# Moving the second mixer's Strassen weight-form sums (`weight_sums`) from the vector engine to GpSimd

A Trainium2 kernel in raw Bass, reviewed for correctness before it was run.

## The reference

~~~python
import math
import jax, jax.numpy as jnp
from jax import lax
import numpy as np
D_MODEL = 1024
BATCH = 1
SEQ = 512
DEPTH = 2
CHUNK = 64
EPS = 1e-6
N_EVEN = (DEPTH + 1) // 2
N_ODD = DEPTH // 2
A_WIDTH = 512
A_BLOCKS = 8
A_BLOCK = A_WIDTH // A_BLOCKS
CONV_WIDTH = 4
RG_C = 8.0
B_HEADS = 8
B_HEAD_DIM = 64
B_WIDTH = B_HEADS * B_HEAD_DIM
LEFT_CHUNKS = 8
BAND = LEFT_CHUNKS + 1
REL_CLIP = 256
AB_IN = 2 * A_WIDTH + 3 * B_WIDTH
AB_MIX = A_WIDTH + B_WIDTH
C_HEADS = 8
C_DK = 128
C_DV = 128
C_WIDTH = C_HEADS * C_DK
C_IN = 2 * C_HEADS * C_DK + 2 * C_HEADS * C_DV
N_GROUPS = 4
EXPERTS_PER_GROUP = 8
N_EXPERTS = N_GROUPS * EXPERTS_PER_GROUP
TOP_K = 2
D_EXPERT = 512
MOE_BLOCK = 128
kernel_name = "hybrid_rglru_chunkattn_hgrn2_hmoe"
def rms_norm(x, g):
    xf = x.astype(jnp.float32)
    y = xf * lax.rsqrt(jnp.mean(xf * xf, axis=-1, keepdims=True) + EPS)
    return (y * g.astype(jnp.float32)).astype(x.dtype)
def causal_depthwise_conv(x, w, b):
    S = x.shape[1]
    xp = jnp.pad(x, ((0, 0), (CONV_WIDTH - 1, 0), (0, 0)))
    y = b
    for j in range(CONV_WIDTH):
        y = y + w[j] * xp[:, j:j + S]
    return y
def rg_lru(x, w_a, b_a, w_x, b_x, lam):
    B_, S, _ = x.shape
    xb = x.reshape(B_, S, A_BLOCKS, A_BLOCK)
    r = jax.nn.sigmoid((jnp.einsum('bsnc,ncd->bsnd', xb, w_a).reshape(B_, S, A_WIDTH) + b_a).astype(jnp.float32))
    i = jax.nn.sigmoid((jnp.einsum('bsnc,ncd->bsnd', xb, w_x).reshape(B_, S, A_WIDTH) + b_x).astype(jnp.float32))
    log_a = RG_C * r * jax.nn.log_sigmoid(lam.astype(jnp.float32))
    a = jnp.exp(log_a)
    u = jnp.sqrt(-jnp.expm1(2.0 * log_a)) * (i * x.astype(jnp.float32))
    def combine(left, right):
        a1, b1 = left
        a2, b2 = right
        return a1 * a2, a2 * b1 + b2
    _, h = lax.associative_scan(combine, (a, u), axis=1)
    return h.astype(x.dtype)
def chunked_rel_attention(q, k, v, rel_bias):
    B_, S = q.shape[:2]
    NC = S // CHUNK
    qc = q.reshape(B_, NC, CHUNK, B_HEADS, B_HEAD_DIM)
    band_idx = jnp.arange(NC)[:, None] + jnp.arange(BAND)[None, :]
    def gather_band(t):
        tc = t.reshape(B_, NC, CHUNK, B_HEADS, B_HEAD_DIM)
        tp = jnp.pad(tc, ((0, 0), (LEFT_CHUNKS, 0), (0, 0), (0, 0), (0, 0)))
        return tp[:, band_idx].reshape(B_, NC, BAND * CHUNK, B_HEADS, B_HEAD_DIM)
    kb = gather_band(k)
    vb = gather_band(v)
    qpos = jnp.arange(CHUNK)
    kpos = ((jnp.arange(BAND)[:, None] - LEFT_CHUNKS) * CHUNK + jnp.arange(CHUNK)[None, :]).reshape(-1)
    rel = jnp.clip(qpos[:, None] - kpos[None, :], -REL_CLIP, REL_CLIP) + REL_CLIP
    bias = rel_bias[:, rel].astype(jnp.float32)
    valid = (jnp.arange(NC)[:, None] - LEFT_CHUNKS + jnp.arange(BAND)[None, :]) >= 0
    valid = jnp.repeat(valid, CHUNK, axis=1)
    s = jnp.einsum('bcihd,bckhd->bchik', qc, kb, preferred_element_type=jnp.float32) * (B_HEAD_DIM ** -0.5)
    s = s + bias[None, None]
    s = jnp.where(valid[None, :, None, None, :], s, -1e30)
    p = jax.nn.softmax(s, axis=-1)
    o = jnp.einsum('bchik,bckhd->bcihd', p.astype(v.dtype), vb)
    return o.reshape(B_, S, B_WIDTH)
def mixer_ab(h, w_in, conv_w, conv_b, w_a, b_a, w_x, b_x, lam, rel_bias, w_out):
    B_, S = h.shape[:2]
    z = h @ w_in
    xa, ga, q, k, v = jnp.split(z, [A_WIDTH, 2 * A_WIDTH, 2 * A_WIDTH + B_WIDTH, 2 * A_WIDTH + 2 * B_WIDTH], axis=-1)
    ya = rg_lru(causal_depthwise_conv(xa, conv_w, conv_b), w_a, b_a, w_x, b_x, lam) * jax.nn.gelu(ga)
    hs = (B_, S, B_HEADS, B_HEAD_DIM)
    yb = chunked_rel_attention(q.reshape(hs), k.reshape(hs), v.reshape(hs), rel_bias)
    return jnp.concatenate([ya, yb], axis=-1) @ w_out
def hgrn2_mixer(h, w_in, lb, norm_g, w_out):
    B_, S = h.shape[:2]
    NC = S // CHUNK
    f32 = jnp.float32
    z = h @ w_in
    q, fz, i, g = jnp.split(z, [C_HEADS * C_DK, 2 * C_HEADS * C_DK, 2 * C_HEADS * C_DK + C_HEADS * C_DV], axis=-1)
    lbf = lb.astype(f32)
    f = lbf + (1.0 - lbf) * jax.nn.sigmoid(fz.astype(f32))
    log_f = jnp.log(f)
    kk = 1.0 - f
    q = jax.nn.silu(q.astype(f32))
    def heads(t, d):
        return t.astype(f32).reshape(B_, NC, CHUNK, C_HEADS, d).transpose(1, 0, 3, 2, 4)
    qc, kc, lfc, vc = heads(q, C_DK), heads(kk, C_DK), heads(log_f, C_DK), heads(i, C_DV)
    causal = jnp.tril(jnp.ones((CHUNK, CHUNK), dtype=bool))
    def step(state, inp):
        qj, kj, lfj, vj = inp
        b = jnp.cumsum(lfj, axis=-2)
        diff = b[..., :, None, :] - b[..., None, :, :]
        decay = jnp.exp(jnp.where(causal[:, :, None], diff, -jnp.inf))
        attn = jnp.einsum('bhtk,bhsk,bhtsk->bhts', qj, kj, decay)
        o = jnp.einsum('bhts,bhsv->bhtv', attn, vj) + jnp.einsum('bhtk,bhkv->bhtv', qj * jnp.exp(b), state)
        b_last = b[..., -1:, :]
        new_state = jnp.exp(b_last[..., 0, :])[..., None] * state + jnp.einsum('bhsk,bhsv->bhkv', kj * jnp.exp(b_last - b), vj)
        return new_state, o
    s0 = jnp.zeros((B_, C_HEADS, C_DK, C_DV), f32)
    _, o = lax.scan(step, s0, (qc, kc, lfc, vc))
    o = o.transpose(1, 0, 3, 2, 4).reshape(B_, S, C_HEADS, C_DV)
    o = o * lax.rsqrt(jnp.mean(o * o, axis=-1, keepdims=True) + EPS)
    o = o.reshape(B_, S, C_HEADS * C_DV) * norm_g.astype(f32) * jax.nn.silu(g.astype(f32))
    return o.astype(h.dtype) @ w_out
def hier_moe(h, router_group, router_expert, w_gate, w_up, w_down):
    B_, S, D = h.shape
    T = B_ * S
    f32 = jnp.float32
    xt = h.reshape(T, D)
    g_prob = jax.nn.softmax(jnp.dot(xt, router_group, preferred_element_type=f32), axis=-1)
    g_gate, g_idx = lax.top_k(g_prob, 1)
    e_logits = jnp.dot(xt, router_expert, preferred_element_type=f32).reshape(T, N_GROUPS, EXPERTS_PER_GROUP)
    e_sel = e_logits[jnp.arange(T), g_idx[:, 0]]
    e_val, e_idx = lax.top_k(e_sel, TOP_K)
    gate = g_gate * jax.nn.softmax(e_val, axis=-1)
    expert = g_idx * EXPERTS_PER_GROUP + e_idx
    A = T * TOP_K
    e_flat = expert.reshape(A)
    w_flat = gate.reshape(A)
    tok_flat = jnp.repeat(jnp.arange(T, dtype=jnp.int32), TOP_K)
    order = jnp.argsort(e_flat)
    e_sorted = e_flat[order]
    counts = jnp.bincount(e_flat, length=N_EXPERTS)
    padded = (counts + MOE_BLOCK - 1) // MOE_BLOCK * MOE_BLOCK
    pad_end = jnp.cumsum(padded)
    pad_start = pad_end - padded
    start = jnp.cumsum(counts) - counts
    dest = pad_start[e_sorted] + (jnp.arange(A) - start[e_sorted])
    n_blocks = -(-(A + N_EXPERTS * (MOE_BLOCK - 1)) // MOE_BLOCK)
    P = n_blocks * MOE_BLOCK
    slot_tok = jnp.full((P,), T, dtype=jnp.int32).at[dest].set(tok_flat[order])
    slot_w = jnp.zeros((P,), f32).at[dest].set(w_flat[order])
    block_expert = jnp.minimum(jnp.searchsorted(pad_end, jnp.arange(n_blocks) * MOE_BLOCK, side='right'), N_EXPERTS - 1)
    x_pad = jnp.concatenate([xt, jnp.zeros((1, D), xt.dtype)], axis=0)
    def expert_block(args):
        toks, e = args
        xb = x_pad[toks]
        hb = jax.nn.silu(xb @ w_gate[e]) * (xb @ w_up[e])
        return hb @ w_down[e]
    y_blocks = lax.map(expert_block, (slot_tok.reshape(n_blocks, MOE_BLOCK), block_expert))
    y = jax.ops.segment_sum(y_blocks.reshape(P, D).astype(f32) * slot_w[:, None], slot_tok, num_segments=T + 1)[:T]
    return y.astype(h.dtype).reshape(B_, S, D)
def setup_inputs(seed: int = 0) -> dict:
    key = jax.random.key(seed)
    ks = jax.random.split(key, 24)
    def nrm(k, shape, scale):
        return jax.random.normal(k, shape, jnp.float32) * scale
    u = jax.random.uniform(ks[11], (N_EVEN, A_WIDTH), jnp.float32, minval=0.9, maxval=0.999)
    log_a = jnp.log(u) / RG_C
    rg_lambda = log_a - jnp.log(-jnp.expm1(log_a))
    return {
        "x": nrm(ks[0], (BATCH, SEQ, D_MODEL), 1.0),
        "norm_mix_g": 1.0 + nrm(ks[1], (DEPTH, D_MODEL), 0.02),
        "norm_ffn_g": 1.0 + nrm(ks[2], (DEPTH, D_MODEL), 0.02),
        "norm_final_g": 1.0 + nrm(ks[3], (D_MODEL,), 0.02),
        "ab_w_in": nrm(ks[4], (N_EVEN, D_MODEL, AB_IN), D_MODEL ** -0.5),
        "ab_conv_w": nrm(ks[5], (N_EVEN, CONV_WIDTH, A_WIDTH), CONV_WIDTH ** -0.5),
        "ab_conv_b": nrm(ks[6], (N_EVEN, A_WIDTH), 0.01),
        "rg_w_a": nrm(ks[7], (N_EVEN, A_BLOCKS, A_BLOCK, A_BLOCK), A_BLOCK ** -0.5),
        "rg_b_a": nrm(ks[8], (N_EVEN, A_WIDTH), 0.01),
        "rg_w_x": nrm(ks[9], (N_EVEN, A_BLOCKS, A_BLOCK, A_BLOCK), A_BLOCK ** -0.5),
        "rg_b_x": nrm(ks[10], (N_EVEN, A_WIDTH), 0.01),
        "rg_lambda": rg_lambda,
        "attn_rel_bias": nrm(ks[12], (N_EVEN, B_HEADS, 2 * REL_CLIP + 1), 0.1),
        "ab_w_out": nrm(ks[13], (N_EVEN, AB_MIX, D_MODEL), AB_MIX ** -0.5),
        "c_w_in": nrm(ks[14], (N_ODD, D_MODEL, C_IN), D_MODEL ** -0.5),
        "c_lb_logits": nrm(ks[15], (N_ODD + 1, C_WIDTH), 0.5),
        "c_norm_g": 1.0 + nrm(ks[16], (N_ODD, C_HEADS * C_DV), 0.02),
        "c_w_out": nrm(ks[17], (N_ODD, C_HEADS * C_DV, D_MODEL), (C_HEADS * C_DV) ** -0.5),
        "moe_router_group": nrm(ks[18], (DEPTH, D_MODEL, N_GROUPS), D_MODEL ** -0.5),
        "moe_router_expert": nrm(ks[19], (DEPTH, D_MODEL, N_EXPERTS), D_MODEL ** -0.5),
        "moe_w_gate": nrm(ks[20], (DEPTH, N_EXPERTS, D_MODEL, D_EXPERT), D_MODEL ** -0.5),
        "moe_w_up": nrm(ks[21], (DEPTH, N_EXPERTS, D_MODEL, D_EXPERT), D_MODEL ** -0.5),
        "moe_w_down": nrm(ks[22], (DEPTH, N_EXPERTS, D_EXPERT, D_MODEL), D_EXPERT ** -0.5),
    }
def reference(x, norm_mix_g, norm_ffn_g, norm_final_g, ab_w_in, ab_conv_w, ab_conv_b, rg_w_a, rg_b_a, rg_w_x, rg_b_x, rg_lambda, attn_rel_bias, ab_w_out, c_w_in, c_lb_logits, c_norm_g, c_w_out, moe_router_group, moe_router_expert, moe_w_gate, moe_w_up, moe_w_down):
    lb_all = jnp.cumsum(jax.nn.softmax(c_lb_logits.astype(jnp.float32), axis=0), axis=0)
    h = x
    for layer in range(DEPTH):
        j = layer // 2
        hn = rms_norm(h, norm_mix_g[layer])
        if layer % 2 == 0:
            mix = mixer_ab(hn, ab_w_in[j], ab_conv_w[j], ab_conv_b[j], rg_w_a[j], rg_b_a[j], rg_w_x[j], rg_b_x[j], rg_lambda[j], attn_rel_bias[j], ab_w_out[j])
        else:
            mix = hgrn2_mixer(hn, c_w_in[j], lb_all[j], c_norm_g[j], c_w_out[j])
        h = h + mix
        h = h + hier_moe(rms_norm(h, norm_ffn_g[layer]), moe_router_group[layer], moe_router_expert[layer], moe_w_gate[layer], moe_w_up[layer], moe_w_down[layer])
    return rms_norm(h, norm_final_g)
_drawn_inputs = setup_inputs
def setup_inputs(seed=0):
    import zlib
    import numpy as np
    out = dict(_drawn_inputs(seed))
    spreads = {}
    factors = {'norm_final_g': 8.991, 'rg_b_a': 22.563, 'rg_b_x': 5.039, 'c_norm_g': 3.296}
    for name, (base, spread) in spreads.items():
        noise = np.random.default_rng([zlib.crc32(name.encode()), seed]).standard_normal(out[name].shape)
        drawn = base * np.exp(spread * noise) if base else spread * noise
        out[name] = __import__('jax').numpy.asarray(drawn.astype(out[name].dtype))
    for name, factor in factors.items():
        out[name] = (out[name] * factor).astype(out[name].dtype)
    return out
~~~

## The kernel before

This version passed the check below.

Parts that the change does not touch are left out, as marked.

~~~python
from contextlib import ExitStack
import math
import numpy as np
import concourse.bass as bass
from concourse import mybir
ALU = mybir.AluOpType
ACT = mybir.ActivationFunctionType
AX = mybir.AxisListType
F32 = mybir.dt.float32
U32 = mybir.dt.uint32
I32 = mybir.dt.int32
P = 128
D = 1024
T = 512
NT = T // P
NC = D // P
EPS = 1e-6
HEADS_B = 8
AW = 512
CONV = 4
CLIP = 256
HEADS_C = 8
LEVELS = 7
NG, NPG = 4, 8
NE = NG * NPG
F = 512
FC = F // P
CAP = 56
ROW = 64
BURST = 4
BLOCKS = -(-T // CAP)
LATE = 4
NS = NE - LATE
NK = NE - 2
PICK = 2
PB = 2
CB = NC // PB
OFF = float(1 << 20)
SLOTS, SLOT = 9, 8 * 512
EXPERT_SLOTS = ((3, 4, 5), (6, 7, 1), (2, 0, 8))
HALVES = ((NE - 2, 0), (NE - 2, 1), (NE - 1, 0), (NE - 1, 1), (NE - 1, 2))
GELU_A, GELU_B = 0.044715, 0.7978845608028654
H2 = T // 2
KH = NC // 2
UNITS = 8
UNIT_OF = {"xa": 0, "ga": 2, "q": 4, "k": 6}
W_SLOT, V_SLOT = (1, 2, 6, 0, 1, 2, 0, 1), 0
BEFORE = {4: 0, 5: 1, 6: 3, 7: 4}
COLS = [("mix_g", 2 * NC), ("ffn_g", 2 * NC), ("conv_w", 4 * CONV), ("conv_b", 4), ("b_a", 4), ("b_x", 4),
# ... lines 50 to 64 left out
def trunk(nc, x, cols, final_g, ab_w_in, rg_w_a, rg_w_x, bias_rev, ab_w_out, c_w_in, c_w_out, router,
          w_gate, w_up, w_down, out):
    with ExitStack() as ctx:
        def sb(name, shape, dt=F32):
            return ctx.enter_context(nc.sbuf_tensor("sb_" + name, shape, dt))
        def sem(name):
            return ctx.enter_context(nc.semaphore(name))
# ... lines 72 to 109 left out
        y_d = [nc.dram_tensor(f"expert_rows{l}", [2 * T, D], F32).ap() for l in range(2)]
        bias_d = nc.dram_tensor("bias_rows", [HEADS_B, 640], F32).ap()
        ps = [ctx.enter_context(nc.psum_tensor(f"ps{b}", [P, 512], F32)) for b in range(8)]
# ... lines 113 to 143 left out
        def w_new(u, i):
            return ring[:, W_SLOT[u], 2048 + 512 * i:2560 + 512 * i].rearrange("p (c n) -> p c n", c=KH)
        def w_form(u, form):
            raw = w_raw(u)
            return {"11": raw[:, 0:KH, 0:P], "22": raw[:, KH:NC, P:2 * P], "5": raw[:, KH:NC, 0:P],
# ... lines 149 to 246 left out
        NA = HEADS_B // 2 * NT
        FIRST = (6, 0)
        def moe_bank(l, k):
            return (FIRST[l] + k) % 8
        ADD_BANKS = ((0, 1), (2, 6), (3, 5), (4, 7))
# ... lines 252 to 349 left out
        def by_partition(w):
            return w.rearrange("a (p c) n -> (a p) (c n)", p=P)
        def head_form(H, form):
            if form in ("1", "6", "7"):
                return m1["w_sums"][:, H % 2, ("1", "6", "7").index(form), :].rearrange("p (c n) -> p c n", c=KH)
# ... lines 355 to 365 left out
        def _(sp):
            for t in range(NT):
                sp.dma_start(xs[:, t, :], x[0, t * P:(t + 1) * P, :]).then_inc(x_in[t], 16)
            def unit_load(u):
                sp.dma_start(w_raw(u), ab_w_in[0][:, u * 256:(u + 1) * 256].rearrange("(c p) n -> p c n", p=P)
                             ).then_inc(ring_in[W_SLOT[u]], 16)
            def out_load(nb):
                s, _ = w0_in[UNITS + nb]
                sp.dma_start(wblock(s, NC), ab_w_out[0][:, nb * 512:(nb + 1) * 512].rearrange("(c p) n -> p c n", p=P)
                             ).then_inc(ring_in[s], 16)
            for i in range(4):
                sp.dma_start(wblock(V_SLOT, NC)[:, 2 * i:2 * i + 2, :],
# ... lines 378 to 421 left out
            for nb in range(2):
                wait_drained(sp, ("Y2", UNITS - 3 + nb))
                out_load(nb)
            for hd in range(4, HEADS_B):
                strip(hd)
            def weight_load(l, e, part):
                w, (s, _) = (w_gate, w_up, w_down)[part], e_in[l * NE + e][part]
                sp.dma_start(ring[:, s, :], by_partition(w[l, e:e + 1])).then_inc(ring_in[s], 16)
            def half_load(l, e, part, half):
                w, (s, _), n = (w_gate, w_up, w_down)[part], e_in[l * NE + e][part], SLOT // 2
                sp.dma_start(ring[:, s, half * n:(half + 1) * n],
                             by_partition(w[l, e:e + 1])[:, half * n:(half + 1) * n]
                             ).then_inc(half_in[e, part] if half == 0 and (e, part) in HALVES else ring_in[s], 16)
            def moe_loads(l):
                if l == 0:
# ... lines 437 to 443 left out
                else:
                    wait_full(sp, ("qg_Y2", HEADS_C - 1))
                    weight_load(l, 0, 0)
                    weight_load(l, 0, 1)
# ... lines 448 to 460 left out
                def piece(e, lo, hi):
                    for part in range(2):
                        w, (s, _) = (w_gate, w_up)[part], e_in[l * NE + e][part]
                        sp.dma_start(ring[:, s, lo * 512:hi * 512], by_partition(w[l, e:e + 1])[:, lo * 512:hi * 512]
                                     ).then_inc(ring_in[s], 16)
                sp.wait_ge(gu_half, 4 * l + 1)
                piece(3, 0, 2)
# ... lines 468 to 527 left out
            for i, (s, _) in enumerate(w1_in):
# ... lines 529 to 532 left out
                if i >= 3:
                    wait_full(sp, ("c", i - 3, 2))
                    wait_full(sp, ("qg_Y2", i - 3))
                if i < HEADS_C:
                    sp.dma_start(ring[:, s, :], c_w_in[i]).then_inc(ring_in[s], 16)
                else:
                    nb = i - HEADS_C
                    sp.dma_start(wblock(s, NC), c_w_out[0][:, nb * 512:(nb + 1) * 512]
                                 .rearrange("(c p) n -> p c n", p=P)).then_inc(ring_in[s], 16)
            moe_loads(1)
            more_loads(1)
# ... lines 544 to 549 left out
        def _(pe):
# ... lines 551 to 572 left out
            def out_part(l, block, y, t, nb, c):
                s, k = block
                job = ("out", l, t, nb)
                if c == 0:
                    pe.wait_ge(ring_in[s], 16 * k)
                    opens(job)
                mm = nc.tensor.matmul(bank(job)[:], y[:, c, t * P:(t + 1) * P], wblock(s, NC)[:, c, :],
# ... lines 580 to 677 left out
            def unit_main(u, first=True, rest=True):
                if first:
                    s, k = w0_in[u]
                    pe.wait_ge(ring_in[s], 16 * k)
                    X = opens(("X", u))
                    pe.wait_ge(forms_ready, 5 * u + 2)
                    product(X[:, 0:H2], u, "5", "22", True, False)
                    pe.wait_ge(forms_ready, 5 * u + 4)
                    fills(product(X[:, H2:T], u, "2", "11", False, True), ("X", u))
                if rest:
                    if u == 0:
                        pe.wait_ge(x_formed, 5)
                    Y = opens(("Y", u))
                    product(Y[:, 0:H2], u, "11", "3", True, False)
                    fills(product(Y[:, H2:T], u, "22", "4", False, True), ("Y", u))
                    Z = opens(("Z", u))
                    pe.wait_ge(forms_ready, 5 * u + 5)
                    fills(product(Z[:, 0:H2], u, "1", "1", True, True), ("Z", u))
            def unit_late(u):
                Y = opens(("Y2", u))
# ... lines 698 to 710 left out
            def scores(n):
# ... lines 712 to 715 left out
                N = (i + 1) * P
# ... lines 717 to 822 left out
            def first_gate_up(l):
                for e in range(2):
                    for s, k in e_in[l * NE + e][0:2]:
                        pe.wait_ge(ring_in[s], 16 * k)
                    opens(("gu", l, e))
                    for b in range(4):
# ... lines 829 to 839 left out
            def out_rows(l, e):
                s, k = e_in[l * NE + e][2]
                pe.wait_ge(ring_in[s], 16 * k)
                wait_drained(pe, ("ht", l, e))
                opens(("dn", l, e))
                fills(down(l, EXPERT_SLOTS[e % 3]), ("dn", l, e))
            def expert(l, e):
                g, q = e // PICK, e % PICK
                if e >= 2:
                    three = EXPERT_SLOTS[e % 3]
                    for s, k in e_in[l * NE + e][0:2]:
                        pe.wait_ge(ring_in[s], 16 * k)
                    opens(("gu", l, e))
                    if q == 0:
# ... lines 854 to 868 left out
            def last_gate_up(l, e, cs):
                for part in range(2):
                    if cs[0] == 0 and (e, part) in HALVES:
                        pe.wait_ge(half_in[e, part], 16 * (l + 1))
                    else:
                        s, k = e_in[l * NE + e][part]
                        pe.wait_ge(ring_in[s], 16 * k)
                if cs[0] == 0:
                    opens(("gu", l, e))
# ... lines 878 to 885 left out
            def last_down(l, e, cs):
                if cs[0] == 0 and (e, 2) in HALVES:
                    pe.wait_ge(half_in[e, 2], 16 * (l + 1))
                else:
                    s, k = e_in[l * NE + e][2]
                    pe.wait_ge(ring_in[s], 16 * k)
                if cs[0] == 0:
                    wait_drained(pe, ("ht", l, e))
# ... lines 894 to 1002 left out
            def proj1(H, k):
                s, n = w1_in[H]
                if k == 0:
                    pe.wait_ge(ring_in[s], 16 * n)
                w = ring[:, s, :].rearrange("p (c k n) -> p c k n", c=NC, k=4)
                dst = opens(("c", H, k))
# ... lines 1009 to 1020 left out
            def query_gate(H, k):
                done = 5 * UNITS + 5 * H
                if k == 0:
                    pe.wait_ge(forms_ready, done + 4)
                    X = opens(("qg_X", H))
                    head_product(X[:, 0:H2], H, "5", "22", True, False)
# ... lines 1027 to 1029 left out
                    Y = opens(("qg_Y", H))
                    head_product(Y[:, 0:H2], H, "11", "3", True, False)
                    fills(head_product(Y[:, H2:T], H, "22", "4", False, True), ("qg_Y", H))
                else:
                    if H == 0:
                        pe.wait_ge(x_formed, 10)
                    pe.wait_ge(forms_ready, done + 5)
                    Z = opens(("qg_Z", H))
                    fills(head_product(Z[:, 0:H2], H, "1", "1", True, True), ("qg_Z", H))
                    Y = opens(("qg_Y2", H))
                    head_product(Y[:, 0:H2], H, "6", "6", False, False, True)
                    fills(head_product(Y[:, H2:T], H, "7", "7", False, True, True), ("qg_Y2", H))
            def level(H, L):
                if L == 0:
# ... lines 1044 to 1089 left out
            turn_rows(2, (1,))
            s, n = w1_in[0]
            pe.wait_ge(ring_in[s], 16 * n)
            opens(("c", 0, 2))
            for t in range(NT):
# ... lines 1095 to 1102 left out
            for H in range(1, HEADS_C + 2):
                for k in range(4):
# ... lines 1105 to 1108 left out
                    if k == 0 and H == HEADS_C + 1:
                        pe.wait_ge(y_ready, HEADS_C - 1)
                        for t in range(NT):
                            out_part(1, w1_in[8], m1["y"], t, 0, HEADS_C - 2)
                    if k == 0 and H >= 2:
                        head_out(H - 2)
                    if k == 1 and H == HEADS_C + 1:
                        for c in range(3):
                            out_part(1, w1_in[9], m1["y"], 0, 1, c)
                    if k == 1 and H >= 2:
                        head_sum(H - 2)
                    if H == HEADS_C:
                        pe.wait_ge(y_ready, HEADS_C - 2)
                        for c in range(HEADS_C - 2):
                            out_part(1, w1_in[8], m1["y"], k, 0, c)
                    if 1 <= H <= HEADS_C:
                        level(H - 1, 2 * k)
# ... lines 1126 to 1130 left out
            for c in range(3, HEADS_C - 1):
                out_part(1, w1_in[9], m1["y"], 0, 1, c)
            pe.wait_ge(y_ready, HEADS_C)
            out_proj(1, w1_in[8:10], m1["y"], ([HEADS_C - 1] * NT, [HEADS_C - 1, 0, 0, 0]))
            moe(1)
        @block.scalar
        def _(act):
            A = nc.scalar.activation
# ... lines 1139 to 1251 left out
            for n in range(NA + 1):
                if n < NA:
                    N = (n % NT + 1) * P
# ... lines 1255 to 1259 left out
                if n >= 1:
                    q = n - 1
                    N = (q % NT + 1) * P
# ... lines 1263 to 1328 left out
            for H in range(HEADS_C + 2):
                new, G, O = H < HEADS_C, H - 1, H - 2
                core, outp = 0 <= G < HEADS_C, O >= 0
                if core:
                    exp_level(G, 1)
                    exp_level(G, 2)
# ... lines 1335 to 1347 left out
                if outp:
# ... lines 1349 to 1351 left out
                    A(m1["sq"], bank(("o", O))[:], ACT.Square).then_inc(osq_ready, 1)
                if core:
                    exp_level(G, 3)
                    exp_level(G, 4)
# ... lines 1356 to 1365 left out
                if outp:
# ... lines 1367 to 1371 left out
                    A(m1["rs"], m1["rs"], ACT.Exp, scale=-0.5).then_inc(rs_ready, 1)
                if core:
                    wait_full(act, ("khT", G))
                    if G > 0:
# ... lines 1376 to 1378 left out
                    exp_level(G, 6)
                if core:
                    exp_level(G, 7)
                if new:
                    wait_drained(act, ("qg_Y2", H))
                    if H >= 2:
                        act.wait_ge(qk_ready, (H - 1) * LEVELS)
# ... lines 1386 to 1394 left out
        def _(pool):
# ... lines 1396 to 1436 left out
            def unit_forms(u):
                slot, n = w0_in[u]
                pool.wait_ge(ring_in[slot], 16 * n)
                if u in BEFORE:
                    wait_full(pool, ("Y2", BEFORE[u]))
                f = lambda form: w_form(u, form)
                g.tensor_tensor(f("7"), f("5"), f("22"), ALU.add).then_inc(forms_ready, 1)
                pool.wait_ge(forms_ready, 5 * u + 1)
                g.tensor_tensor(f("5"), f("5"), f("11"), ALU.add).then_inc(forms_ready, 1)
                g.tensor_tensor(f("6"), f("2"), f("11"), ALU.add).then_inc(forms_ready, 1)
                pool.wait_ge(forms_ready, 5 * u + 3)
                g.tensor_tensor(f("2"), f("2"), f("22"), ALU.add).then_inc(forms_ready, 1)
                g.tensor_tensor(f("1"), f("11"), f("22"), ALU.subtract).then_inc(forms_ready, 1)
            for u in range(UNITS):
                unit_forms(u)
            def scatter_rows(l, j, idx):
# ... lines 1453 to 1465 left out
                pool.sem_inc(ov_done, 1)
            def more_blocks(l):
                pool.wait_ge(flag_ready, l + 1)
                more = pool.value_load(flag[0:1, l:l + 1], min_val=0, max_val=1)
                o, per_e = ov[l], BLOCKS - 1
                with pool.If(more > 0):
                    pool.wait_ge(o["pe"], 1)
                    pool.wait_ge(o["tab"], 2 * per_e)
                    with pool.Fori(0, NE) as e:
                        with pool.Fori(0, per_e) as b:
                            n = e * per_e + b
                            g.tensor_copy(si[:], rio[:, bass.ds(b * NE + e, 1)]).then_inc(o["idx"], 1)
                            pool.wait_ge(o["idx"], n + 1)
                            pool.wait_ge(o["dve"], n * 4 + 4)
                            scatter_rows(l, 0, si[:, 0:1]).then_inc(o["scatter"], 16)
                            pool.wait_ge(o["scatter"], n * 16 + 16)
                            pool.sem_inc(moving, 1)
            moe(0)
            def mix_level(G, L):
                m = P >> L
                nb = T // (2 * m)
                view = lambda t: t.rearrange("p (a b) -> p a b", a=nb)
                e, qk = view(m1["e"][:, L % 2, :]), view(m1["qk"][:, L % 2, :])
                q, kk = view(m1["q"][:, G % 2, :]), view(m1["kk"][:, G % 2, :])
                pool.wait_ge(e_exp, G * LEVELS + L)
                if L == 1:
                    pool.wait_ge(silu_ready, head_silus(G, 1))
                    pool.wait_ge(kk_ready, G + 1)
                if L >= 3:
                    wait_full(pool, ("lev", G, L - 2))
                elif G > 0:
                    wait_full(pool, ("lev", G - 1, L + 4 if L == 2 else 7))
                g.tensor_tensor(qk[:, :, 0:m], kk[:, :, 0:m], e[:, :, 0:m], ALU.mult)
                g.tensor_tensor(qk[:, :, m:2 * m], q[:, :, m:2 * m], e[:, :, m:2 * m], ALU.mult
                                ).then_inc(qk_ready, 1)
            for H in range(HEADS_C + 1):
                new, G = H < HEADS_C, H - 1
                core = G >= 0
                if core:
                    mix_level(G, 1)
                    mix_level(G, 2)
                    pool.wait_ge(dl_exp, G + 1)
                    g.tensor_tensor(m1["dl"], m1["dl"],
                                    m1["kk"][:, G % 2, 0:3 * P].rearrange("p (a b) -> p a b", a=3), ALU.mult
                                    ).then_inc(kh_ready, 1)
                if new:
                    pool.wait_ge(f_ready, H + 1)
                    if H >= 2:
                        wait_full(pool, ("lev", H - 2, 0))
                    g.tensor_scalar(m1["kk"][:, H % 2, :], m1["f"], -1.0, 1.0, ALU.mult, ALU.add).then_inc(kk_ready, 1)
                if core:
                    for L in (3, 4):
                        mix_level(G, L)
                    pool.wait_ge(eb_ready, G + 1)
                    if G >= 2:
                        wait_full(pool, ("o", G - 2))
                    g.tensor_tensor(m1["qe"][:, G % 2, :], m1["q"][:, G % 2, :], m1["eb"], ALU.mult
                                    ).then_inc(qe_ready, 1)
                    for L in (5, 6, 7):
                        mix_level(G, L)
                if new:
                    pool.wait_ge(silu_ready, head_silus(H, 2))
                    g.tensor_scalar(m1["sg"][:, H % 2, :], m1["sg"][:, H % 2, :], at["norm_g"][:, H:H + 1], None,
                                    ALU.mult).then_inc(sgg_ready, 1)
            moe(1)
            pool.wait_ge(final_in, 16)
            wait_full(pool, ("gu", 1, NS + 1))
            g.tensor_copy(fin_c.rearrange("p (c q) -> p c q", c=NC), chunked(fin_g)).then_inc(fin_ready, 1)
        @block.vector
        def _(dve):
            v = nc.vector
            st = Steps(dve, dve_step)
            def norm_col(n, t):
                dve.wait_ge(std_ready, n * NT + t + 1)
                v.reciprocal(rstd[:, n, t:t + 1], std[:, n, t:t + 1]).then_inc(rstd_ready, 1)
            def norm_rows(n, t):
                dve.wait_ge(rstd_ready, n * NT + t + 1)
                src, dst = xs[:, t, :], xh[:, t, :]
                if n == 2:
# ... lines 1545 to 1564 left out
            def choose(l, t):
# ... lines 1566 to 1570 left out
                M0, M1, M, S = (hx[k][:, t, :] for k in ("M0", "M1", "M", "S"))
                col = lambda i: top[:, i, t:t + 1]
                st.then(v.tensor_reduce(col(0), lg, AX.X, ALU.max))
                st.then(v.scalar_tensor_tensor(out=g4, in0=lg, scalar=col(0), in1=gkey[:], op0=ALU.is_equal,
# ... lines 1575 to 1577 left out
                st.then(v.tensor_tensor(em.rearrange("p (g k) -> p g k", g=NG), le,
                                        pen.unsqueeze(2).broadcast_to([P, NG, NPG]), ALU.add))
                drains(v.tensor_scalar(ex[:, t, 0:NG], lg, col(0), None, ALU.subtract), job)
                for k, dst in ((0, M0), (1, M1)):
                    st.then(v.tensor_reduce(col(2 + k), em, AX.X, ALU.max))
# ... lines 1583 to 1591 left out
                v.tensor_scalar(M1, key, col(4), None, ALU.is_equal)
                v.tensor_tensor(ex[:, t, NG:NG + 1], col(3), col(2), ALU.subtract)
                dve.wait_ge(one_hot, l * NT + t + 1)
                if t == 0:
# ... lines 1596 to 1645 left out
            B21, B22 = xT[:, KH:NC, 0:H2], xT[:, KH:NC, H2:T]
            v.scalar_tensor_tensor(out=m0["x6"], in0=B11, scalar=-1.0, in1=B12, op0=ALU.mult, op1=ALU.subtract
                                   ).then_inc(x_formed, 1)
            v.scalar_tensor_tensor(out=m0["x7"], in0=B21, scalar=-1.0, in1=B22, op0=ALU.mult, op1=ALU.subtract
                                   ).then_inc(x_formed, 1)
            v.tensor_tensor(m0["x1"], B11, B22, ALU.add).then_inc(x_formed, 1)
# ... lines 1652 to 1657 left out
            st.then(v.tensor_tensor(lb[:], at["lb0"], at["lb1"], ALU.max))
            v.tensor_tensor(lbt[:, 0, :], at["lb0"], lb[:], ALU.subtract).then_inc(lb_in, 1)
            v.tensor_tensor(lbt[:, 1, :], at["lb1"], lb[:], ALU.subtract).then_inc(lb_in, 1)
            dve.wait_ge(rtab_in, 16)
            v.tensor_copy(m0["rtab"][0:HEADS_B, 0:255], m0["rtab"][0:HEADS_B, 255:256].broadcast_to([HEADS_B, 255])
# ... lines 1663 to 1665 left out
            dve.wait_ge(x_formed, 3)
            v.tensor_tensor(B12, B12, B22, ALU.subtract).then_inc(x_formed, 1)
            v.tensor_tensor(B21, B21, B11, ALU.subtract).then_inc(x_formed, 1)
            dve.wait_ge(lam_exp, 1)
            st.then(v.tensor_scalar(w, u, 2.0, None, ALU.add))
# ... lines 1671 to 1678 left out
            st.then(v.tensor_scalar(w, lam, 0.0, 0.5, ALU.min, ALU.mult))
            st.then(v.tensor_tensor(acc, w, acc, ALU.subtract))
            v.tensor_scalar(cl[:, 0, :], acc, 16.0, None, ALU.mult).then_inc(cl_ready, 1)
            v.tensor_scalar(cl[:, 1, :], acc, -16.0, None, ALU.mult).then_inc(cl_ready, 1)
# ... lines 1683 to 1707 left out
            def unit_rest(u):
# ... lines 1709 to 1712 left out
                v.scalar_tensor_tensor(out=m0["u"][:, 0, :], in0=bank(job)[:, 0:H2], scalar=-sc,
                                       in1=kept_sums(u)[:, 1, :], op0=ALU.mult, op1=ALU.subtract).then_inc(u_made, 1)
                ins = v.scalar_tensor_tensor(out=m0["u"][:, 1, :], in0=bank(job)[:, 0:H2], scalar=sc,
                                             in1=kept_sums(u)[:, 0, :], op0=ALU.mult, op1=ALU.subtract)
                drains(ins, job)
            def unit_ends(u):
# ... lines 1719 to 1782 left out
            for n in range(NA + 3):
# ... lines 1784 to 1797 left out
                if 1 <= n <= NA:
                    q = n - 1
                    N = (q % NT + 1) * P
# ... lines 1801 to 2003 left out
            def final_rows(t, first):
                n = slice(first, NC)
                wide = lambda row: row.rearrange("p (c q) -> p c q", c=NC)[:, n, :]
                norm_col(4, t)
                dve.wait_ge(rstd_ready, 4 * NT + t + 1)
# ... lines 2009 to 2046 left out
                else:
                    combine(l, 2, (1,))
                    add_late(l, 0)
                    add_late(l, 1)
                    weigh(0, D)
                    norm_col(4, 0)
                    add_late(l, 2)
                    final_rows(1, 0)
                    add_late(l, 3)
                    weigh(3, D // 2)
                    final_rows(2, 0)
                    final_rows(3, NC // 2)
            dve.wait_ge(lb_exp, 1)
            st.then(v.tensor_tensor(lbt[:, 0, :], lbt[:, 2, :], lbt[:, 3, :], ALU.add))
            st.then(v.reciprocal(lbt[:, 0, :], lbt[:, 0, :]))
            st.then(v.tensor_tensor(lb[:], lbt[:, 2, :], lbt[:, 0, :], ALU.mult))
            st.then(v.tensor_scalar(oml[:], lb[:], -1.0, 1.0, ALU.mult, ALU.add))
            moe(0)
            def weight_sums(H, forms):
                f = lambda form: head_form(H, form)
                done = 5 * UNITS + 5 * H
                if "7" in forms:
                    s, n = w1_in[H]
                    dve.wait_ge(ring_in[s], 16 * n)
                    if H >= 2:
                        wait_full(dve, ("qg_Y2", H - 2))
                    v.tensor_tensor(f("7"), f("5"), f("22"), ALU.add).then_inc(forms_ready, 1)
                    dve.wait_ge(forms_ready, done + 1)
                    v.tensor_tensor(f("5"), f("5"), f("11"), ALU.add).then_inc(forms_ready, 1)
                if "6" in forms:
                    v.tensor_tensor(f("6"), f("2"), f("11"), ALU.add).then_inc(forms_ready, 1)
                    dve.wait_ge(forms_ready, done + 3)
                    v.tensor_tensor(f("2"), f("2"), f("22"), ALU.add).then_inc(forms_ready, 1)
                if "1" in forms:
                    v.tensor_tensor(f("1"), f("11"), f("22"), ALU.subtract).then_inc(forms_ready, 1)
            def token_sums():
                wait_full(dve, ("dn", 0, NE - 2))
                for t in range(NT):
                    for half in range(2):
                        wait_drained(dve, ("xt", 2, t, half))
                B11, B12 = xT[:, 0:KH, 0:H2], xT[:, 0:KH, H2:T]
                B21, B22 = xT[:, KH:NC, 0:H2], xT[:, KH:NC, H2:T]
                v.tensor_tensor(m1["x3"], B12, B22, ALU.subtract).then_inc(x_formed, 1)
                v.tensor_tensor(m1["x4"], B21, B11, ALU.subtract).then_inc(x_formed, 1)
                v.tensor_tensor(m1["x1"], B11, B22, ALU.add).then_inc(x_formed, 1)
                v.scalar_tensor_tensor(out=m1["x6"], in0=B11, scalar=-1.0, in1=B12, op0=ALU.mult, op1=ALU.subtract
                                       ).then_inc(x_formed, 1)
                v.scalar_tensor_tensor(out=m1["x7"], in0=B21, scalar=-1.0, in1=B22, op0=ALU.mult, op1=ALU.subtract
                                       ).then_inc(x_formed, 1)
            def head_mid(H):
                job = ("qg_Y", H)
                wait_drained(dve, ("qg_X", H))
                wait_full(dve, job)
                if H > 0:
                    dve.wait_ge(silu_ready, head_silus(H - 1, 2))
                drains(v.tensor_tensor(raw_blocks[:, 1:3, :], bank(job)[:].rearrange("p (b t) -> p b t", b=2),
                                       m1["kept"], ALU.add), job)
            def head_rest(H):
                job = ("qg_Z", H)
                wait_full(dve, job)
                v.scalar_tensor_tensor(out=raw_blocks[:, 3, :], in0=bank(job)[:, 0:H2], scalar=-1.0,
                                       in1=m1["kept"][:, 1, :], op0=ALU.mult, op1=ALU.subtract).then_inc(u_made, 1)
                drains(v.tensor_tensor(raw_blocks[:, 0, :], bank(job)[:, 0:H2], m1["kept"][:, 0, :], ALU.subtract), job)
            def head_ends(H):
                job = ("qg_Y2", H)
                wait_full(dve, job)
                wait_drained(dve, ("qg_Z", H))
                dve.wait_ge(u_made, UNITS + H + 1)
                ends = raw_blocks[:, ::-3, :]
                drains(v.scalar_tensor_tensor(out=ends, in0=bank(job)[:].rearrange("p (b t) -> p b t", b=2),
                                              scalar=-1.0, in1=ends, op0=ALU.mult, op1=ALU.add), job)
            weight_sums(0, "7561")
            token_sums()
            def sub_level(G, L):
                m = P >> L
                nb = T // (2 * m)
                b = m1["b"][:, G % 2, :].rearrange("p (a b) -> p a b", a=nb)
                e = m1["e"][:, L % 2, :].rearrange("p (a b) -> p a b", a=nb)
                mid = b[:, :, m - 1:m].broadcast_to([P, nb, m])
                if L == 1:
                    dve.wait_ge(b_ready, G + 1)
                last = G * LEVELS + L - 2 if L > 2 else G * LEVELS + (0 if L == 1 else -1)
                if last > 0:
                    dve.wait_ge(qk_ready, last)
                v.tensor_tensor(e[:, :, 0:m], mid, b[:, :, 0:m], ALU.subtract)
                v.tensor_tensor(e[:, :, m:2 * m], b[:, :, m:2 * m], mid, ALU.subtract).then_inc(e_sub, 1)
            def take_level(G, L):
                job = ("lev", G, L)
                src = bank(job)[:].rearrange("p (a b) -> p a b", a=NT)
                dst = m1["attn"][:, G % 2, :].rearrange("p (a b) -> p a b", a=NT)
# ... lines 2137 to 2147 left out
                elif L == 1:
                    pairs = lambda t: t.rearrange("p (a z) b -> p a z b", z=2)
                    for z in range(2):
                        ins = v.tensor_copy(pairs(dst)[0:64, :, z, 64:128], pairs(src)[64 * z:64 * z + 64, :, z, 64:128])
                    drains(ins, job)
                else:
                    wait_drained(dve, ("lev", G, L - 1))
                    drains(v.copy_predicated(dst, masks[:, L - 1, :].bitcast(U32).unsqueeze(1).broadcast_to([P, NT, P]), src), job)
            for H in range(HEADS_C + 2):
                new, G, O = H < HEADS_C, H - 1, H - 2
                core, outp = 0 <= G < HEADS_C, O >= 0
                if core:
                    sub_level(G, 1)
                    sub_level(G, 2)
                    b3 = m1["b"][:, G % 2, 0:3 * P].rearrange("p (a b) -> p a b", a=3)
                    if G > 0:
                        wait_full(dve, ("khT", G - 1))
                    v.tensor_tensor(m1["dl"], b3[:, :, P - 1:P].broadcast_to([P, 3, P]), b3, ALU.subtract
                                    ).then_inc(dl_sub, 1)
                if H < HEADS_C - 1:
                    weight_sums(H + 1, "7")
                if core:
                    take_level(G, 0)
                if new:
                    wait_drained(dve, ("c", H, 0))
                    v.tensor_scalar(m1["f"], m1["f"], oml[:, H:H + 1], lb[:, H:H + 1], ALU.mult, ALU.add
                                    ).then_inc(f_ready, 1)
                if core:
                    sub_level(G, 3)
                    take_level(G, 1)
                    sub_level(G, 4)
                if H < HEADS_C - 1:
                    weight_sums(H + 1, "6")
                if core:
                    take_level(G, 2)
                if new:
                    head_mid(H)
                    dve.wait_ge(lf_ready, H + 1)
                    b = m1["b"][:, H % 2, :]
                    v.tensor_tensor_scan(b, keep, b, 0.0, ALU.mult, ALU.add).then_inc(b_ready, 1)
                if outp:
                    dve.wait_ge(rs_ready, O + 1)
                    wait_full(dve, ("o", O))
                    drains(v.tensor_tensor(m1["rs"], bank(("o", O))[:], m1["rs"], ALU.mult), ("o", O))
                    wait_drained(dve, ("o", O))
                    dve.wait_ge(sgg_ready, O + 1)
                    v.tensor_tensor(m1["y"][:, O, :], m1["rs"], m1["sg"][:, O % 2, :], ALU.mult).then_inc(y_ready, 1)
                if new:
                    head_rest(H)
                if core:
                    sub_level(G, 5)
                    take_level(G, 3)
                    sub_level(G, 6)
                if new:
                    head_ends(H)
                if core:
                    take_level(G, 4)
                    job = ("dst", G)
                    wait_full(dve, job)
                    dve.wait_ge(eb_ready, G + 1)
                    if G >= 2:
                        wait_full(dve, ("o", G - 2))
                    stt, src = m1["st"][:, G % 2, :], bank(job)
                    st.then(v.tensor_copy(stt[:, 0:P], src[:, 0:P]))
                    st.then(v.scalar_tensor_tensor(out=stt[:, P:2 * P], in0=stt[:, 0:P],
                                                   scalar=m1["eb"][:, 2 * P - 1:2 * P], in1=src[:, P:2 * P],
                                                   op0=ALU.mult, op1=ALU.add))
                    drains(v.scalar_tensor_tensor(out=stt[:, 2 * P:3 * P], in0=stt[:, P:2 * P],
                                                  scalar=m1["eb"][:, 3 * P - 1:3 * P], in1=src[:, 2 * P:3 * P],
                                                  op0=ALU.mult, op1=ALU.add), job)
                    sub_level(G, 7)
                    take_level(G, 5)
                if H < HEADS_C - 1:
                    weight_sums(H + 1, "1")
                if core:
                    take_level(G, 6)
                    take_level(G, 7)
            mixer_end(1)
            moe(1)
    return nc
def kernel(**inputs):
    import numpy as _np
    import concourse.bacc as _bacc
    from concourse import mybir as _mybir
    from concourse.bass_utils import run_bass_kernel_spmd as _run
    a = {k: _np.asarray(v) for k, v in inputs.items()}
    def chunks(vector):
        return vector.reshape(-1, P).T
    cols = _np.concatenate(
        [chunks(a["norm_mix_g"][l]) for l in range(2)] + [chunks(a["norm_ffn_g"][l]) for l in range(2)]
        + [a["ab_conv_w"][0].reshape(CONV, 4, P).transpose(2, 1, 0).reshape(P, 4 * CONV)]
        + [chunks(a[k][0]) for k in ("ab_conv_b", "rg_b_a", "rg_b_x", "rg_lambda")]
        + [chunks(a["c_lb_logits"][i]) for i in range(2)] + [chunks(a["c_norm_g"][0])], axis=1)
# ... lines 2241 to 2251 left out
    for name, value in feeds.items():
        value = _np.ascontiguousarray(value)
        arrays[f"in_{name}_dram"] = value
        args.append(nc.dram_tensor(f"in_{name}_dram", value.shape, _mybir.dt.from_np(value.dtype),
                                   kind="ExternalInput").ap())
    out = nc.dram_tensor("out_dram", (1, T, D), F32, kind="ExternalOutput").ap()
# ... lines 2258 to 2261 left out
~~~

## The change

The change takes load off the vector engine in the second mixer by forming the query/gate weight combinations 7, 5, 6, 2 and 1 on GpSimd, which already does this for the first mixer in `unit_forms`. Head 0 is formed right after GpSimd's part of the first MoE. Each later head is formed one trip ahead, in three pieces placed between the `mix_level` calls. The `forms_ready` numbering and the waits on `ring_in` and `qg_Y2` stay the same, so the tensor engine's side needs no edit.

~~~diff
--- before.py
+++ after.py
@@ -1480,8 +1480,26 @@
                             scatter_rows(l, 0, si[:, 0:1]).then_inc(o["scatter"], 16)
                             pool.wait_ge(o["scatter"], n * 16 + 16)
                             pool.sem_inc(moving, 1)
             moe(0)
+            def weight_sums(H, forms):
+                f = lambda form: head_form(H, form)
+                done = 5 * UNITS + 5 * H
+                if "7" in forms:
+                    s, n = w1_in[H]
+                    pool.wait_ge(ring_in[s], 16 * n)
+                    if H >= 2:
+                        wait_full(pool, ("qg_Y2", H - 2))
+                    g.tensor_tensor(f("7"), f("5"), f("22"), ALU.add).then_inc(forms_ready, 1)
+                    pool.wait_ge(forms_ready, done + 1)
+                    g.tensor_tensor(f("5"), f("5"), f("11"), ALU.add).then_inc(forms_ready, 1)
+                if "6" in forms:
+                    g.tensor_tensor(f("6"), f("2"), f("11"), ALU.add).then_inc(forms_ready, 1)
+                    pool.wait_ge(forms_ready, done + 3)
+                    g.tensor_tensor(f("2"), f("2"), f("22"), ALU.add).then_inc(forms_ready, 1)
+                if "1" in forms:
+                    g.tensor_tensor(f("1"), f("11"), f("22"), ALU.subtract).then_inc(forms_ready, 1)
+            weight_sums(0, "7561")
             def mix_level(G, L):
                 m = P >> L
                 nb = T // (2 * m)
                 view = lambda t: t.rearrange("p (a b) -> p a b", a=nb)
@@ -1507,23 +1525,30 @@
                     pool.wait_ge(dl_exp, G + 1)
                     g.tensor_tensor(m1["dl"], m1["dl"],
                                     m1["kk"][:, G % 2, 0:3 * P].rearrange("p (a b) -> p a b", a=3), ALU.mult
                                     ).then_inc(kh_ready, 1)
+                if H < HEADS_C - 1:
+                    weight_sums(H + 1, "7")
                 if new:
                     pool.wait_ge(f_ready, H + 1)
                     if H >= 2:
                         wait_full(pool, ("lev", H - 2, 0))
                     g.tensor_scalar(m1["kk"][:, H % 2, :], m1["f"], -1.0, 1.0, ALU.mult, ALU.add).then_inc(kk_ready, 1)
                 if core:
-                    for L in (3, 4):
-                        mix_level(G, L)
+                    mix_level(G, 3)
+                if H < HEADS_C - 1:
+                    weight_sums(H + 1, "6")
+                if core:
+                    mix_level(G, 4)
                     pool.wait_ge(eb_ready, G + 1)
                     if G >= 2:
                         wait_full(pool, ("o", G - 2))
                     g.tensor_tensor(m1["qe"][:, G % 2, :], m1["q"][:, G % 2, :], m1["eb"], ALU.mult
                                     ).then_inc(qe_ready, 1)
                     for L in (5, 6, 7):
                         mix_level(G, L)
+                if H < HEADS_C - 1:
+                    weight_sums(H + 1, "1")
                 if new:
                     pool.wait_ge(silu_ready, head_silus(H, 2))
                     g.tensor_scalar(m1["sg"][:, H % 2, :], m1["sg"][:, H % 2, :], at["norm_g"][:, H:H + 1], None,
                                     ALU.mult).then_inc(sgg_ready, 1)
@@ -2061,25 +2086,8 @@
             st.then(v.reciprocal(lbt[:, 0, :], lbt[:, 0, :]))
             st.then(v.tensor_tensor(lb[:], lbt[:, 2, :], lbt[:, 0, :], ALU.mult))
             st.then(v.tensor_scalar(oml[:], lb[:], -1.0, 1.0, ALU.mult, ALU.add))
             moe(0)
-            def weight_sums(H, forms):
-                f = lambda form: head_form(H, form)
-                done = 5 * UNITS + 5 * H
-                if "7" in forms:
-                    s, n = w1_in[H]
-                    dve.wait_ge(ring_in[s], 16 * n)
-                    if H >= 2:
-                        wait_full(dve, ("qg_Y2", H - 2))
-                    v.tensor_tensor(f("7"), f("5"), f("22"), ALU.add).then_inc(forms_ready, 1)
-                    dve.wait_ge(forms_ready, done + 1)
-                    v.tensor_tensor(f("5"), f("5"), f("11"), ALU.add).then_inc(forms_ready, 1)
-                if "6" in forms:
-                    v.tensor_tensor(f("6"), f("2"), f("11"), ALU.add).then_inc(forms_ready, 1)
-                    dve.wait_ge(forms_ready, done + 3)
-                    v.tensor_tensor(f("2"), f("2"), f("22"), ALU.add).then_inc(forms_ready, 1)
-                if "1" in forms:
-                    v.tensor_tensor(f("1"), f("11"), f("22"), ALU.subtract).then_inc(forms_ready, 1)
             def token_sums():
                 wait_full(dve, ("dn", 0, NE - 2))
                 for t in range(NT):
                     for half in range(2):
@@ -2114,9 +2122,8 @@
                 dve.wait_ge(u_made, UNITS + H + 1)
                 ends = raw_blocks[:, ::-3, :]
                 drains(v.scalar_tensor_tensor(out=ends, in0=bank(job)[:].rearrange("p (b t) -> p b t", b=2),
                                               scalar=-1.0, in1=ends, op0=ALU.mult, op1=ALU.add), job)
-            weight_sums(0, "7561")
             token_sums()
             def sub_level(G, L):
                 m = P >> L
                 nb = T // (2 * m)
@@ -2163,10 +2170,8 @@
                     if G > 0:
                         wait_full(dve, ("khT", G - 1))
                     v.tensor_tensor(m1["dl"], b3[:, :, P - 1:P].broadcast_to([P, 3, P]), b3, ALU.subtract
                                     ).then_inc(dl_sub, 1)
-                if H < HEADS_C - 1:
-                    weight_sums(H + 1, "7")
                 if core:
                     take_level(G, 0)
                 if new:
                     wait_drained(dve, ("c", H, 0))
@@ -2175,10 +2180,8 @@
                 if core:
                     sub_level(G, 3)
                     take_level(G, 1)
                     sub_level(G, 4)
-                if H < HEADS_C - 1:
-                    weight_sums(H + 1, "6")
                 if core:
                     take_level(G, 2)
                 if new:
                     head_mid(H)
@@ -2216,11 +2219,8 @@
                                                   scalar=m1["eb"][:, 3 * P - 1:3 * P], in1=src[:, 2 * P:3 * P],
                                                   op0=ALU.mult, op1=ALU.add), job)
                     sub_level(G, 7)
                     take_level(G, 5)
-                if H < HEADS_C - 1:
-                    weight_sums(H + 1, "1")
-                if core:
                     take_level(G, 6)
                     take_level(G, 7)
             mixer_end(1)
             moe(1)
~~~

## The check

The check is the build for the chip, then a run in the instruction-level simulator with its race detector on. The run must end, and the outputs must be finite and agree with the reference within bounds. The ways it can end:

A. it passes
B. a data race: two accesses to the same memory (SBUF, PSUM or DRAM) that nothing orders, a PSUM bank conflict among them
C. a semaphore race: a wait that different increments can meet, or an increment or clear that is not ordered with a wait and can change what the wait sees
D. deadlock or hang: instructions wait on each other for ever, whether the build finds the cycle, the simulator stops, or the run times out
E. NaN or inf turns up in an output or on the way
F. wrong values: finite, but they differ from the reference by more than the check allows
G. a read of memory that was never written or still holds another tile's data, or an access out of bounds
H. the build refuses the kernel: no space, an operand or instruction that the hardware rules do not allow, or a check of the builder such as low-precision accumulation
I. the chip stops the program with an error

## The review, before the run

**Semaphore counts.** `unit_forms` makes 5·8 = 40 increments of `forms_ready`. Head H then adds five, in the order 7, 5, 6, 2, 1, which matches `done = 5 * UNITS + 5 * H`. GpSimd is now the only incrementer. The waits at `done + 1` and `done + 3` guard the in-place writes of forms 5 and 2, as `unit_forms` does. Safe.

**Coverage of heads.** Head 0 is formed before the loop. `H < HEADS_C - 1` covers heads 1 to 7, with all three pieces in each trip. Safe.

**Deadlock.** In trip H, `weight_sums(H + 1, "7")` waits for `qg_Y2` of head H-1 and for load H+1.
- DVE's `head_ends(H-1)` needs that same `qg_Y2` in its trip H-1. That comes before the trip-H `sub_level` feeding `mix_level(G, 1)`, so the wait is already met.
- From trip 2 on, load H+1 waits only on jobs of head H-2.
- In trip 0, `f_ready` comes from DVE and ACT without needing head 1's forms.

No cycle found.

**Steady-state reuse.** `w_sums[:, H % 2]` is rewritten only after `wait_full(pool, ("qg_Y2", H - 2))`. The ring slot is reloaded after `qg_Y2(i-3)`, and PE reaches that only after `done + 5`. Safe.

**Operands.** These are fp32 SBUF `tensor_tensor` ops with no PSUM operand, which is legal on GpSimd. The arithmetic is unchanged.

**DVE's lost `ring_in` wait.** `token_sums` keeps its own waits on `("dn", 0, NE - 2)` and the `xt` drains. Later DVE work waits on PE jobs. Safe.

**First write of `w_sums`: least trusted.** Heads 0 and 1 skip the `qg_Y2` wait. The only explicit guard on their first write is `pool.wait_ge(ring_in[s], 16 * n)`. That orders the weight slot `s`, but says nothing directly about the memory behind `m1["w_sums"]`.

The ring is 9 × 16 KiB, so m1 must reuse expert slots. `w_sums` is 2·3·512 fp32 = 12 KiB. The five token forms are 5·4·256 fp32 = 20 KiB. Together they fill exactly two slots. Layer 1 loads expert 0's gate and up, slots 3 and 4, as soon as `("qg_Y2", HEADS_C - 1)` is full. That is precisely when those buffers die, so `w_sums` very probably lies in slots 3 and 4.

In layer 0 the last user of slots 3 and 4 is expert 30 (30 % 3 = 0, slots 3, 4, 5). Its gate and up weights arrive by `half_load` and PE reads them late in the MoE.

- **Before:** DVE reached `weight_sums(0, …)` after its own `moe(0)`. That must include adding the late experts' results, because the next norm needs them. DVE was therefore behind PE's reads of expert 30.
- **After:** GpSimd's `moe(0)` appears to deal with scatters of the first NK = 30 experts and the overflow blocks. After `moe(1)` GpSimd still has `wait_full(pool, ("gu", 1, NS + 1))`, expert 29, before it writes `fin_c`. So the end of its `moe` does not appear to imply gu 30.

About PE's reads, the `ring_in` wait adds only what SP waited for before loading `w1_in[0]`. The slot of `w1_in[0]` is most naturally 0, freed by expert 29. That load is a prefetch, and nothing visible holds it until gu 30.

GpSimd can therefore write forms 7, 6 and 1 of head 0 over expert 30's gate/up weights while PE's reads are in flight. Slots of expert 31 would be no better. A wait on PE's last use, like the one in `token_sums`, is missing on GpSimd.

The left-out SP waits and m1 layout could still close this, for instance if load 0 waited for the last expert. Nothing shown does so.

Chances: A 0.23, B 0.66, C 0.02, D 0.03, E 0.01, F 0.02, G 0.02, H 0.01, I 0.00.

Forecast: B

## The result

The version failed with a data race.

~~~text
RaceCondition: Single-core race (core 0)
WRITE(sb_ring) without proper synchronization with prior op READ(sb_ring) which is PE instruction #2562, but this WRITE is only synchronized with PE instructions through #2552.
Prior Instruction I-4001 :  PE Matmult out=[dt.float32@ps5_set+32768:[[512, 56], [1, 512]]] in=[dt.float32@sb_ring_set+18432:[[36864, 128], [1, 512]], dt.float32@sb_work_set+1344:[[8832, 128], [1, 56]]] start_tensor_calc=False stop_tensor_calc=False tile_size=(128, 64) tile_position=(0, 64) 
Current Instruction I-10262 :  PL TensorTensor wait:S[ring_in0]>=240 out=[dt.float32@sb_ring_set+18432:[[36864, 128], [1, 512]]] in=[dt.float32@sb_ring_set+2176:[[36864, 128], [512, 4], [1, 128]], dt.float32@sb_ring_set+2432:[[36864, 128], [512, 4], [1, 128]]] op=AluOpType.add  update:S[forms_ready]++1
~~~

## The repair

A later version passed the same check. Against the failing version:

~~~diff
--- before.py
+++ after.py
@@ -1481,18 +1481,20 @@
                             pool.wait_ge(o["scatter"], n * 16 + 16)
                             pool.sem_inc(moving, 1)
             moe(0)
             def weight_sums(H, forms):
                 f = lambda form: head_form(H, form)
                 done = 5 * UNITS + 5 * H
                 if "7" in forms:
                     s, n = w1_in[H]
                     pool.wait_ge(ring_in[s], 16 * n)
+                    if H == 0:
+                        wait_full(pool, ("dn", 0, NE - 2))
                     if H >= 2:
                         wait_full(pool, ("qg_Y2", H - 2))
                     g.tensor_tensor(f("7"), f("5"), f("22"), ALU.add).then_inc(forms_ready, 1)
                     pool.wait_ge(forms_ready, done + 1)
                     g.tensor_tensor(f("5"), f("5"), f("11"), ALU.add).then_inc(forms_ready, 1)
                 if "6" in forms:
                     g.tensor_tensor(f("6"), f("2"), f("11"), ALU.add).then_inc(forms_ready, 1)
                     pool.wait_ge(forms_ready, done + 3)
                     g.tensor_tensor(f("2"), f("2"), f("22"), ALU.add).then_inc(forms_ready, 1)
~~~

## Why

**What the message names.** The writer is GpSimd's `TensorTensor` add with `update:S[forms_ready]++1`, writing `sb_ring_set+18432`. The prior reader is a PE matmul whose moving operand is the same 512 elements.

`sb_ring` has 36864 elements per partition, which is 9 slots of `SLOT` = 4096. Offset 18432 = 4 · 4096 + 2048, so it is slot 4, chunk 4 of 8.

**The reader.** Slot 4 is the second entry of `EXPERT_SLOTS[0] = (3, 4, 5)`, so it holds `w_up` of the experts with e % 3 = 0. The matmul fits that job:
- Its 56 stationary columns are `CAP`.
- Both start and stop are False, as for a middle chunk.

The last such expert in layer 0 is 30 = `NE - 2`.

**The writer.** The add is form "7" = "5" + "22". The inputs start at 2176 = 4 · 512 + 128 and 2432 = 4 · 512 + 384, in slot 0 from chunk `KH` on. Form "7" is index 2 of `("1", "6", "7")`. For an even head, `w_sums` therefore starts at 18432 − 2 · 512 = 17408. Its 3072 elements end at 20480, the end of slot 4. Head 0 fits best.

**The missing order.** Before this write the moved code has only `pool.wait_ge(ring_in[s], 16 * n)`. In the message that is `S[ring_in0]>=240`, the load of slot 0. Slot 0 carries `w_up` of experts with e % 3 = 2, the last being expert 29. A reload of slot 0 shows that PE has finished with slot 0. It does not show the same of slot 4, where `w_sums` lies.

Everything GpSimd had waited for put it behind PE only through #2552, while the read is #2562. The guard `if H >= 2: wait_full(pool, ("qg_Y2", H - 2))` does not apply to heads 0 and 1.

On the vector engine the same lines ran after that engine's own `moe(0)` and passed. The order was inherited from the vector engine's earlier work and did not travel with the lines. Which vector wait supplied it is not settled.

**The repair.** It adds two lines: `if H == 0:` and `wait_full(pool, ("dn", 0, NE - 2))`, before the first write.
- PE's `out_rows` waits for `("ht", l, e)` to be drained before the down product. Given the same dependency for expert 30, its gate and up matmuls, which feed `ht`, are over once `("dn", 0, 30)` is full.
- Head 1 writes later in GpSimd's program order, so the one wait covers it too. From head 2 on, `qg_Y2` guards the buffer.

This is a cure: it creates the missing order and does not merely quiet the detector. It is the same wait that `token_sums` already had on the vector engine. The repair has no unrelated lines.

**Not settled.** The message does not name the expert. Expert 30 follows from the slot table and from the job in the repair. The message names only a PE read. Whether the DMA that filled slot 4 was also unordered with GpSimd's write is not shown.

## On a chip

Yes, it could do harm: if GpSimd ran ahead, it would overwrite a chunk of expert 30's `w_up` before PE read it, and layer 0's output for tokens sent to expert 30 would be wrong. The Trainium skill's page "Trainium Architecture — The Big Picture" says that engines run in parallel, ordered only by semaphores, and that unsynchronised access to the same memory is a real hazard. How often chip timing would bring it about is not run; in the simulated run the tool lists the read as the prior operation.

## The review in hindsight

The review was right, and its deciding step was to ask what the wait covers: "That orders the weight slot `s`, but says nothing directly about the memory behind `m1["w_sums"]`." It then placed `w_sums` in the expert slots from its 12 KiB size and from layer 1's first loads. It named expert 30 as the last layer-0 user and compared where GpSimd and the vector engine stand at the end of their `moe(0)`. It also proposed the wait in `token_sums` as the model, which is the wait the repair added.

The message bears out slot 4 for `w_sums` and slot 0 for the head weights. The review was broader than the evidence. It spoke of gate and up weights and of slots 3 and 4. With head 0 as the writer, the offsets put all of `w_sums` (17408 to 20480) in slot 4, the up weights.

## What to carry to other kernels

When work moves from one engine to another, list what the old engine had already waited for at that point, because that order stays behind. For each moved write, ask who last read or wrote the destination bytes and which wait on the new engine covers that access; a wait for the inputs to arrive does not by itself cover the output buffer. Look hardest at the first trips, where a steady-state guard such as `if H >= 2` does not yet apply and the buffer may still belong to an earlier phase.
